# A change to a kernel

A Trainium2 kernel in raw Bass. Each change is traced through the code before it is run; then its result is given, and at the end why.

## The inputs

From the reference program:

~~~python
D_MODEL = 1024
BATCH = 1
SEQ = 1024
DEPTH = 1
D_MIX = D_MODEL
D_CONV = D_MIX // 2
CONV_GROUPS = 8
CONV_WIDTH = 31
D_HGRN = D_MIX - D_CONV
HGRN_HEADS = 4
HGRN_HEAD_DIM = D_HGRN // HGRN_HEADS
HGRN_CHUNK = 64
D_IN = 2 * D_CONV + 4 * D_HGRN
PEER_HEADS = 8
PEER_KEY_DIM = 256
PEER_N_KEYS = 128
PEER_N_EXPERTS = PEER_N_KEYS * PEER_N_KEYS
PEER_TOPK = 16
PEER_BLOCK = 128
EPS = 1e-6
kernel_name = "hybrid_conv_hgrn2_peer_block"
_drawn_inputs = setup_inputs
def setup_inputs(seed: int = 0) -> dict:
    key = jax.random.key(seed)
    ks = jax.random.split(key, 16)
    f32 = jnp.float32
    nrm = lambda k, shp, sc: jax.random.normal(k, shp, f32) * sc
    return {
        "x": jax.random.normal(ks[0], (BATCH, SEQ, D_MODEL), f32),
        "norm_mix_g": 1.0 + nrm(ks[1], (DEPTH, D_MODEL), 0.02),
        "w_in": nrm(ks[2], (DEPTH, D_MODEL, D_IN), D_MODEL ** -0.5),
        "conv_w": nrm(ks[3], (DEPTH, CONV_WIDTH, D_CONV), CONV_WIDTH ** -0.5),
        "conv_b": nrm(ks[4], (DEPTH, D_CONV), 0.02),
        "conv_norm_g": 1.0 + nrm(ks[5], (DEPTH, D_CONV), 0.02),
        "conv_norm_b": nrm(ks[6], (DEPTH, D_CONV), 0.02),
        "hgrn_lb_logits": nrm(ks[7], (DEPTH + 1, D_HGRN), 0.1),
        "hgrn_norm_g": 1.0 + nrm(ks[8], (DEPTH, D_HGRN), 0.02),
        "w_out": nrm(ks[9], (DEPTH, D_MIX, D_MODEL), D_MIX ** -0.5),
        "norm_ffn_g": 1.0 + nrm(ks[10], (DEPTH, D_MODEL), 0.02),
        "peer_w_query": nrm(ks[11], (DEPTH, D_MODEL, PEER_HEADS * PEER_KEY_DIM), D_MODEL ** -0.5),
        "peer_sub_keys": nrm(ks[12], (DEPTH, PEER_HEADS, 2, PEER_N_KEYS, PEER_KEY_DIM // 2),
                             (PEER_KEY_DIM // 2) ** -0.5),
        "peer_u": nrm(ks[13], (DEPTH, PEER_N_EXPERTS, D_MODEL), D_MODEL ** -0.5),
        "peer_v": nrm(ks[14], (DEPTH, PEER_N_EXPERTS, D_MODEL), 0.5),
        "final_norm_g": 1.0 + nrm(ks[15], (D_MODEL,), 0.02),
    }
def setup_inputs(seed=0):
    import zlib
    import numpy as np
    out = dict(_drawn_inputs(seed))
    spreads = {}
    factors = {}
    for name, (base, spread) in spreads.items():
        noise = np.random.default_rng([zlib.crc32(name.encode()), seed]).standard_normal(out[name].shape)
        drawn = base * np.exp(spread * noise) if base else spread * noise
        out[name] = __import__('jax').numpy.asarray(drawn.astype(out[name].dtype))
    for name, factor in factors.items():
        out[name] = (out[name] * factor).astype(out[name].dtype)
    return out
~~~

## The kernel

This version passes the check below. Parts that the changes do not touch are left out, as marked.

~~~python
from contextlib import ExitStack
import concourse.bass as bass
from concourse import mybir
from concourse.bass import IndirectOffsetOnAxis, ds
P = 128
T = 1024
D = 1024
TB = T // P
KC = D // P
HALF = 512
NH = T // HALF
CG = 4
TAPS = 31
PAD = TAPS - 1
# ... lines 15 to 18 left out
HP = 2 * HEADS
NK = 128
TOPK = 16
SEL = HEADS * TOPK
GATHERED = 2
# ... lines 24 to 30 left out
NSTAT = 16
EPS = 1e-6
# ... lines 33 to 35 left out
XS = 16.0
WS = 256.0
BACK = 1.0 / (XS * WS)
# ... lines 39 to 57 left out
class Ring:
# ... lines 59 to 65 left out
    def high(self, act, s, turn):
        act.wait_ge(self.w_in[s], 16 * turn + 16)
        act.activation(self.wh[:, s, :], self.wf[:, s, :], ACT.Copy, scale=WS)
        act.activation(self.wf[:, s, :], self.wf[:, s, :], ACT.Copy, scale=WS).then_inc(self.w_hi, 1)
    def low(self, pool, s, item):
        pool.wait_ge(self.w_hi, item + (self.base + 1))
        pool.tensor_tensor(self.wl[:, s, :], self.wf[:, s, :], self.wh[:, s, :], ALU.subtract).then_inc(self.w_lo, 1)
# ... lines 73 to 80 left out
    def first_low(self, pool):
        if self.base:
            begin(pool, [self.w_lo], self.base)
        for s in range(2):
            self.low(pool, s, s)
# ... lines 86 to 89 left out
class NormSplit:
    def __init__(self, done, turn, src, scaled, small, psum, banks, ident, gain, xh, xl):
        self.first = TB * turn
        self.src, self.scaled, self.psum, self.banks = src, scaled, psum, banks
        self.ident, self.gain, self.xh, self.xl = ident, gain, xh, xl
        self.ss, self.ms, self.rms, self.rstd = (small[:, TB * i:TB * (i + 1)] for i in range(4))
# ... lines 96 to 98 left out
    def signals(sems):
        return [sems(f"norm_{n}") for n in ("sq", "ms", "rms", "rstd", "scaled", "tp", "hi", "lo")]
    def out(self, t, u):
        return slice(4 * u, 4 * u + 4), slice(t * P, (t + 1) * P)
# ... lines 103 to 109 left out
    def root(self, act, t):
        act.wait_ge(self.ms_done, self.first + t + 1)
        act.activation(self.rms[:, t:t + 1], self.ms[:, t:t + 1], ACT.Sqrt).then_inc(self.rms_done, 1)
    def high(self, act, t):
        for u in range(2):
            k, cols = self.out(t, u)
            act.wait_ge(self.tp_done, 2 * (self.first + t) + u + 1)
            act.activation(self.xh[:, k, cols], self.bank(t, u).rearrange("p (k n) -> p k n", k=4),
                           ACT.Copy).then_inc(self.hi_ok, 1)
    def mean(self, dve, t):
        dve.wait_ge(self.sq_done, self.first + t + 1)
        dve.tensor_scalar(self.ms[:, t:t + 1], self.ss[:, t:t + 1], 1.0 / (D * XS * XS), EPS / (XS * XS),
                          ALU.mult, ALU.add).then_inc(self.ms_done, 1)
    def scale(self, dve, t):
        dve.wait_ge(self.rms_done, self.first + t + 1)
        dve.reciprocal(self.rstd[:, t:t + 1], self.rms[:, t:t + 1]).then_inc(self.rstd_done, 1)
        dve.wait_ge(self.rstd_done, self.first + t + 1)
        dve.scalar_tensor_tensor(out=self.scaled[:, t % 3, :], in0=self.src[:, t, :], scalar=self.rstd[:, t:t + 1],
                                 in1=self.gain, op0=ALU.mult, op1=ALU.mult).then_inc(self.scaled_done, 1)
    def low(self, dve, t):
        for u in range(2):
            k, cols = self.out(t, u)
            dve.wait_ge(self.hi_ok, 2 * (self.first + t) + u + 1)
            dve.tensor_tensor(self.xl[:, k, cols], self.bank(t, u).rearrange("p (k n) -> p k n", k=4),
                              self.xh[:, k, cols], ALU.subtract).then_inc(self.lo_ok, 1)
    def transpose(self, pe, t):
        pe.wait_ge(self.scaled_done, self.first + t + 1)
        for u in range(2):
            if t >= 2:
                pe.wait_ge(self.lo_ok, 2 * (self.first + t - 2) + u + 1)
            for j in range(4):
                last = pe.transpose(self.bank(t, u)[:, j * P:(j + 1) * P],
                                    self.scaled[:, t % 3, (4 * u + j) * P:(4 * u + j + 1) * P], self.ident)
            last.then_inc(self.tp_done, 1)
def halves(region):
    return tuple(region[:, 4 * i:4 * i + 4, :].bitcast(F16).rearrange("p a (b n) -> p (a b) n", b=2)
                 for i in range(2))
def hybrid_block(nc, x, const_f, const_b, const_m, const_e, params, mix_g, ffn_g, w_stream, w_v, w_out, w_q,
                 keys, u_t, u_rows, v_t, final_g, out, gates, acts, normed):
    top = ExitStack()
    with top:
        def sb(ctx, name, shape, dt):
            return ctx.enter_context(nc.sbuf_tensor(name, shape, dt))
        def sems(name):
# ... lines 154 to 160 stand in the diff
        lbs = sb(top, "lbs", [P, 8 * CG], F32)
        buffers = (sb(top, "w_ring", [P, 2, D], F32), sb(top, "w_high", [P, 2, D], F16),
                   sb(top, "w_low", [P, 2, D], F16))
        ring_in, ring_q, ring_u = (Ring(sems, label, buffers, base) for label, base in (
            ("w", BASE), ("wq", FOUR), ("u", 0)))
        region_y = sb(top, "region_y", [P, 8, T], F32)
        region_x = sb(top, "region_x", [P, 8, T], F32)
        def param(name):
            return par[:, PAR[name][0]:PAR[name][1]]
        const_in = sems("const_in")
# ... lines 171 to 174 left out
        with ExitStack() as outer:
            spare = sb(outer, "spare_row", [P, D], F32)
            with nc.Block() as blk:
                @blk.sync
                def _(sp):
                    sp.dma_start(cf[:, :], const_f).then_inc(const_in, 16)
                    sp.dma_start(par[:, :], params).then_inc(const_in, 16)
# ... lines 182 to 185 left out
                    sp.wait_ge(const_in, 32)
            region_k = sb(outer, "region_k", [P, 8, T], F32)
            region_w = sb(outer, "region_w", [P, 8, T], F32)
            with ExitStack() as ctx:
                shared = mixer(nc, ctx, sb, sems, norms, psum, x, x_in, gain_in, spare, small, region_x, region_y, region_k, region_w, ident, group_mean,
                               stat, const_b, const_m, param, lbs, ring_in, w_stream, w_v, w_out, acts)
                project_out(nc, ctx, sb, sems, norms, psum, region_x, region_y, region_k, region_w, shared, param, const_e,
                            acts, ident, stat, x, x_in, gain_in, const_in, ffn_g, small, normed, ring_q, q_mm, w_q)
        h_acc = region_x
        xh, xl = halves(region_y)
        rows = sb(top, "rows", [P, GATHERED, 2 * SEL], I32)
# ... lines 197 to 199 left out
        share = sb(top, "share", [P, 3 * T], F32)
# ... lines 201 to 203 left out
        with ExitStack() as ctx:
            select_and_activate(nc, ctx, sb, sems, psum, scores, ident, iota16, const_b, xh, xl, ring_u, u_t,
                                gates, acts, rows, row_gate, dot, normed, u_rows, head)
        with ExitStack() as ctx:
            combine(nc, ctx, sb, sems, psum, h_acc, region_y, buffers, u_rows, v_t, normed, rows, row_gate,
                    dot, small, final_g, out, head)
class Head:
    def __init__(self, sems, scores, gates, acts, v_t, vf, share):
        flat = scores[:, :, :, :].rearrange("p a h n -> p (a h n)")
        size = CPG * TD
        at = flat.shape[1] - 4 * size
        self.vh = flat[:, 0:at].bitcast(BF16).rearrange("p (s c n) -> p s c n", s=2, c=CPG)
        self.gt = flat[:, at:at + 2 * size].rearrange("p (s b c t) -> p s b c t", s=2, c=CPG, t=GT)
        self.at = flat[:, at + 2 * size:at + 4 * size].rearrange("p (s c n) -> p s c n", s=2, c=CPG)
# ... lines 218 to 228 left out
    def weigh(self, dve, g, par, half):
        dve.wait_ge(self.g_in[par], 16 * half + 16 * PIECES)
        dve.wait_ge(self.a_in[par], 16 * half + 16 * PIECES)
        for c in range(CPG):
            a = self.at[:, par, c, :].rearrange("p (b t) -> p b t", t=GT)
            dve.tensor_tensor(a, a, self.gt[:, par, :, c, :], ALU.mult).then_inc(self.w_ok, 1)
    def high_weight(self, act, c):
        act.wait_ge(self.w_ok, c + 1)
        act.activation(self.w_first[0][:, c, :], self.at[:, 0, c, :], ACT.Copy).then_inc(self.w_hi, 1)
    def low_weight(self, pool, c):
        pool.wait_ge(self.w_hi, c + 1)
        pool.tensor_tensor(self.w_first[1][:, c, :], self.at[:, 0, c, :], self.w_first[0][:, c, :],
                           ALU.subtract).then_inc(self.w_lo, 1)
# ... lines 242 to 247 left out
    def load_piece(self, sp, g, i):
# ... lines 249 to 252 left out
        sp.dma_start(self.at[:, g, i, :], self.acts[g, :, i, :]).then_inc(self.a_in[g], 16)
# ... lines 254 to 256 left out
def mixer(nc, ctx, sb, sems, norms, psum, x, x_in, gain_in, spare, small, region_x, y, region_k, region_w, ident, group_mean, stat, const_b, const_m,
# ... lines 258 to 265 left out
    glu = sb(ctx, "glu", [P, CG, PAD + T], F32)
    gte = sb(ctx, "gte", [P, CG, T], F32)
# ... lines 268 to 296 left out
    V_FIRST = 2 * BEFORE_V
# ... lines 298 to 334 left out
    with nc.Block() as blk:
        @blk.sync
        def _(sp):
# ... lines 338 to 354 left out
            def put(j):
                sp.wait_ge(wo_lo, j + 1)
                sp.dma_start(stash[j, :, 0:HALF], wo_h[:, j % 2, :].bitcast(F32)).then_inc(wo_out[j % 2], 16)
                sp.dma_start(stash[KC + j, :, 0:HALF], wo_l[:, j % 2, :].bitcast(F32)).then_inc(wo_out[j % 2], 16)
# ... lines 359 to 374 left out
        def _(pe):
# ... lines 376 to 447 left out
            for n in range(TB):
# ... lines 449 to 483 left out
                pe.matmul(psum[:, C_BANK, :], group_mean, unit(y, n), start=True, stop=True).then_inc(c_mm, 1)
# ... lines 485 to 499 left out
        def _(act):
# ... lines 501 to 515 left out
            def gate(ps, c, h):
                return act.activation(glu[:, ds(c, 1), PAD + h * HALF:PAD + (h + 1) * HALF], ps, ACT.Sigmoid,
                                      scale=BACK)
            def silu_to(buf):
                return lambda ps, c, h: act.activation(buf[:, ds(c, 1), h * HALF:(h + 1) * HALF], ps, ACT.Silu,
                                                       scale=BACK)
# ... lines 522 to 539 left out
            for j in range(V_ITEMS):
# ... lines 541 to 543 left out
                act.activation(wf[:, j % 2, :], wf[:, j % 2, :], ACT.Copy, scale=WS).then_inc(w_hi, 1)
# ... lines 545 to 547 left out
            for t in range(TB):
                act.wait_ge(proj[t % 4], BASE + F[1] + t // 4 + 1)
                act.activation(val[:, t, :], psum[:, t % 4, :], ACT.Copy, scale=BACK).then_inc(proj_out[t % 4], 1)
# ... lines 551 to 554 left out
                act.activation(wo_raw[:, t % 2, :], wo_raw[:, t % 2, :], ACT.Copy, scale=WS).then_inc(wo_hi, 1)
# ... lines 556 to 558 left out
            for c in range(CG):
                act.activation(logf[:, c, :], logf[:, c, :], ACT.Ln, scale=omlb[:, c:c + 1],
                               bias=lb[:, c:c + 1]).then_inc(ln_ok, 1)
# ... lines 562 to 571 left out
            def gates(n):
                _, _, c, cols = gate_half(n)
                act.wait_ge(g_mm, n + 1)
                act.activation(gte[:, c, cols], psum[:, G_BANK, :], ACT.Copy, scale=BACK).then_inc(g_out, 1)
            def levels(n):
# ... lines 577 to 583 left out
                act.activation(k_end, k_end, ACT.Exp, scale=-1.0).then_inc(x_exp, 1)
# ... lines 585 to 595 left out
            def decays(n, first):
# ... lines 597 to 617 left out
                act.activation(k_end_t, bank(2), ACT.Copy).then_inc(kt_ok, 1)
# ... lines 619 to 629 left out
        def _(pool):
            begin(pool, [ring.w_lo, pad_ok, key_ok])
            def low(turn, s, before_v):
                ring.low(pool, s, item(turn, s, before_v))
            pool.memset(glu[:, :, 0:PAD], 0.0).then_inc(pad_ok, 1)
            pool.dma_start(restart[:, :], const_b[:, P * 8:P * 8 + T]).then_inc(restart_in, 16)
# ... lines 636 to 640 left out
            for j in range(V_ITEMS):
                pool.wait_ge(w_hi, BASE + V_FIRST + j + 1)
                pool.tensor_tensor(wvl[:, 2 * j:2 * j + 2, :], wf[:, j % 2, :].rearrange("p (a n) -> p a n", a=2),
                                   wvh[:, 2 * j:2 * j + 2, :], ALU.subtract).then_inc(w_lo, 1)
# ... lines 645 to 647 left out
            for j in range(KC):
                pool.wait_ge(wo_hi, j + 1)
                pool.tensor_tensor(wo_l[:, j % 2, :], wo_raw[:, j % 2, :], wo_h[:, j % 2, :],
                                   ALU.subtract).then_inc(wo_lo, 1)
# ... lines 652 to 654 left out
            for c in range(CG):
                pool.tensor_scalar(key[:, c, :], key[:, c, :], omlb[:, c:c + 1], 1.0,
                                   ALU.mult, ALU.mult).then_inc(key_ok, 1)
# ... lines 658 to 673 left out
        def _(dve):
# ... lines 675 to 679 left out
            dve.tensor_tensor(tmp[1], l0, tmp[0], ALU.subtract).then_inc(lb_step, 1)
            dve.tensor_tensor(tmp[4], l1, tmp[0], ALU.subtract).then_inc(lb_step, 1)
# ... lines 682 to 684 left out
            dve.reciprocal(tmp[0], tmp[5]).then_inc(lb_step, 1)
            dve.wait_ge(lb_step, BASE + 5)
            dve.tensor_tensor(lb, tmp[2], tmp[0], ALU.mult).then_inc(lb_step, 1)
            dve.tensor_tensor(omlb, tmp[3], tmp[0], ALU.mult).then_inc(lb_step, 1)
# ... lines 689 to 697 left out
            def gated(pair, s):
                turn = AS[pair]
                for h in range(NH):
# ... lines 701 to 704 left out
                    dve.scalar_tensor_tensor(out=a, in0=psum[:, b, :], scalar=BACK, in1=a, op0=ALU.mult,
                                             op1=ALU.mult).then_inc(proj_out[b], 1)
# ... lines 707 to 709 left out
            def taps(pair, start, end):
                first = pair * 2 * TAPS
                with dve.Fori(start, end) as tap:
                    for i in range(2):
                        c = 2 * pair + i
                        dve.wait_ge(conv, BASE + 2 * tap + (first + i - 1))
                        dve.scalar_tensor_tensor(out=total(c), in0=glu[:, c, ds(tap, T)],
                                                 scalar=cw[:, ds(tap + c * TAPS, 1)], in1=total(c),
                                                 op0=ALU.mult, op1=ALU.add).then_inc(conv, 1)
# ... lines 719 to 721 left out
            for pair in range(CG // 2):
# ... lines 723 to 725 left out
                for i in range(2):
# ... lines 727 to 729 left out
                    dve.tensor_scalar(total(c), glu[:, c, 0:T], cw[:, c * TAPS:c * TAPS + 1], cbias[:, c:c + 1],
                                      ALU.mult, ALU.add).then_inc(conv, 1)
# ... lines 732 to 739 left out
                for i in range(2):
                    c = 2 * pair + i
                    dve.wait_ge(conv, BASE + first + 2 * PAD + i - 1)
                    dve.scalar_tensor_tensor(out=y[:, c, :], in0=glu[:, c, PAD:PAD + T],
                                             scalar=cw[:, c * TAPS + PAD:c * TAPS + PAD + 1], in1=total(c),
                                             op0=ALU.mult, op1=ALU.add).then_inc(conv, 1)
            dve.wait_ge(restart_in, 16)
            for c in range(CG):
                dve.wait_ge(ln_ok, BASE + c + 1)
                dve.tensor_tensor_scan(logf[:, c, :], restart[:, :], logf[:, c, :], 0.0, ALU.mult,
                                       ALU.add).then_inc(conv, 1)
            begin(dve, [init, x_sub, q_mul, sc_ok, s_ok])
            def exponents(n):
# ... lines 753 to 755 left out
                for l in range(LV):
# ... lines 757 to 759 left out
                    dve.tensor_tensor(seg(lev[l], 2 * hs), bs, ref, ALU.subtract).then_inc(x_sub, 1)
# ... lines 761 to 763 left out
                dve.tensor_tensor(seg(k_end, CHUNK), bs,
                                  bs[:, :, :, CHUNK - 1:CHUNK].to_broadcast([P, CG, P // CHUNK, CHUNK]),
                                  ALU.subtract).then_inc(x_sub, 1)
            def intra(n):
                q_blk = qry[:, :, ds(n * P, P)]
                k_blk = key[:, :, ds(n * P, P)]
                for l in range(LV):
# ... lines 771 to 773 left out
                    dve.tensor_tensor(a, a, seg(k_blk, 2 * hs)[:, :, :, 0:hs], ALU.mult)
                    a = seg(lev[l], 2 * hs)[:, :, :, hs:2 * hs]
                    dve.tensor_tensor(a, a, seg(q_blk, 2 * hs)[:, :, :, hs:2 * hs], ALU.mult).then_inc(q_mul, 1)
                dve.wait_ge(x_exp, BASE + n * (LV + 3) + (LV + 1))
                dve.tensor_tensor(k_end, k_end, k_blk, ALU.mult).then_inc(q_mul, 1)
                dve.wait_ge(x_exp, BASE + n * (LV + 3) + (LV + 2))
                dve.tensor_tensor(q_beg, q_beg, q_blk, ALU.mult).then_inc(q_mul, 1)
# ... lines 781 to 787 left out
            def states(n):
                for c in range(2):
# ... lines 790 to 795 left out
                    for hh in range(CG):
                        last = dve.scalar_tensor_tensor(out=state[1 - c][:, hh, :], in0=state[c][:, hh, :],
                                                        scalar=decay[:, hh, c:c + 1], in1=bank(3 + c)[:, hh, :],
                                                        op0=ALU.mult, op1=ALU.add)
# ... lines 800 to 816 left out
            states(TB - 1)
    return glu, gte, hg_flat, spare, hgrn_gain, wo_in
def project_out(nc, ctx, sb, sems, norms, psum, region_x, y, region_k, region_w, shared, param, const_e, stash, ident, stat,
                x, x_in, gain_in, const_in, ffn_g, small, normed, ring, q_mm, w_q):
    glu, gte, hg_flat, spare, hgrn_gain, wo_in = shared
    h_acc = region_x
    xh, xl = halves(y)
    yh, yl = halves(region_k)
    oh, ol = halves(region_w)
# ... lines 826 to 840 stand in the diff
         "mm", "h_ok", "normed_out"))
    n = NormSplit(norms, 1, h_acc, scaled, small, psum, (0, 1, 2, 3), ident, gain, xh, xl)
    ORDER = [*range(CG, 2 * CG), *range(CG)]
    UNITS = [(c, h) for h in range(NH) for c in ORDER]
    PER_HALF = len(ORDER)
    def at(buf, unit):
        c, h = unit
# ... lines 848 to 862 stand in the diff
                for i, (part, first) in enumerate(((oh, 0), (ol, KC))):
                    sp.dma_start(part[:, k, :].bitcast(F32), stash[first + k.start:first + k.stop, :, 0:HALF].rearrange(
                        "j p n -> p j n")).then_inc(wo_in[i], 16)
            for i in range(TB // 2):
                load_pair(sp, h_acc, x, x_in, i)
                if i == 0:
                    sp.dma_start(gain, ffn_g).then_inc(gain_in, 16)
            ring.first_load(sp, w_q)
            for t in range(GATHERED):
                sp.wait_ge(n.scaled_done, n.first + t + 1)
                sp.dma_start(normed[t, :, :], scaled[:, t, :]).then_inc(normed_out, 16)
# ... lines 874 to 901 stand in the diff
                    pe.wait_ge(ring.w_lo, FOUR + 1)
                    pe.wait_ge(n.lo_ok, 2 * (n.first + TB // 2))
                    pe.wait_ge(h_ok, 2 * TB - 3)
                a = psum[:, EARLY_BANK, :]
                for k in range(start, end):
                    row = slice(k * P, (k + 1) * P)
                    pe.matmul(a, ring.wh[:, 0, row], xh[:, k, 0:HALF], start=(k == 0), stop=False)
                    pe.matmul(a, ring.wh[:, 0, row], xl[:, k, 0:HALF], start=False, stop=False)
# ... lines 910 to 919 stand in the diff
                half = t // (TB // NH)
                rows = slice(t * P, (t + 1) * P)
                if t:
                    pe.wait_ge(low_dve, (half + 1) * CG)
                    pe.wait_ge(low_pool, (half + 1) * CG)
                for h in range(2):
                    i = 2 * t + h
                    cols = slice(h * HALF, (h + 1) * HALF)
                    a = psum[:, 4 + i % 4, :]
                    if i == 2:
                        pe.wait_ge(root_ok, NH)
                    if i >= 4:
                        pe.wait_ge(h_ok, i - 3)
                    for k in ORDER:
                        if i == 0 and k >= CG:
                            pe.wait_ge(low_pool, k - CG + 1)
                        if i == 0 and k < CG:
                            pe.wait_ge(low_dve, k + 1)
                        pe.matmul(a, yh[:, k, rows], oh[:, k, cols], start=(k == ORDER[0]), stop=False)
                        pe.matmul(a, yh[:, k, rows], ol[:, k, cols], start=False, stop=False)
                        last = pe.matmul(a, yl[:, k, rows], oh[:, k, cols], start=False, stop=(k == ORDER[-1]))
                    last.then_inc(o_mm, 1)
                    if i in (1, 2):
                        spreads(PER_HALF + 4 * (i - 1), PER_HALF + 4 * i)
                if t == 2:
                    pe.wait_ge(scaled_ok, len(UNITS))
                if t >= 2:
                    n.transpose(pe, t - 2)
            n.transpose(pe, TB - 2)
            first_query(0, KC // 2)
            n.transpose(pe, TB - 1)
            first_query(KC // 2, KC)
        @blk.scalar
        def _(act):
            g, b = param("conv_g"), param("conv_nb")
            def high(i):
                c, h = UNITS[i]
                hgrn, conv_units = place(i)
                if c >= CG:
                    act.wait_ge(gated_ok, hgrn + 1)
                else:
                    act.wait_ge(silu_ok, conv_units + 1)
                act.activation(at(yh, (c, h)), at(y, (c, h)), ACT.Copy,
                               scale=1.0 if c >= CG else XS).then_inc(hi_ok, 1)
            def shape(i):
                c, h = UNITS[i]
                if c < CG:
# ... lines 967 to 987 stand in the diff
                        high(i - 1)
                high(first + PER_HALF - 1)
            ring.first_high(act)
            for t in range(TB):
                act.wait_ge(h_ok, 2 * t + 2)
                if t == 3:
                    act.wait_ge(normed_out, 16 * GATHERED)
                n.square(act, t)
                n.root(act, t)
                if t == 1:
                    act.wait_ge(low_dve, NH * CG)
                    act.wait_ge(low_pool, NH * CG)
# ... lines 1000 to 1004 left out
        def _(dve):
            def gate(i):
                c, h = UNITS[i]
                if c >= CG:
                    dve.wait_ge(scaled_ok, i + 1)
                    dve.wait_ge(gate_ok, h * CG + c - CG + 1)
                    dve.scalar_tensor_tensor(out=at(y, (c, h)), in0=at(y, (c, h)),
                                             scalar=hgrn_gain[:, c - CG:c - CG + 1], in1=at(gte, (c - CG, h)),
                                             op0=ALU.mult, op1=ALU.mult).then_inc(gated_ok, 1)
            def residual(t):
                dve.wait_ge(x_in[t // 2], 32)
                for h in range(2):
                    i = 2 * t + h
                    dve.wait_ge(o_mm, i + 1)
                    a = h_acc[:, t, h * HALF:(h + 1) * HALF]
                    dve.scalar_tensor_tensor(out=a, in0=psum[:, 4 + i % 4, :], scalar=BACK, in1=a, op0=ALU.mult,
                                             op1=ALU.add).then_inc(h_ok, 1)
            def low(i):
                if UNITS[i][0] < CG:
                    dve.wait_ge(hi_ok, i + 1)
# ... lines 1025 to 1049 stand in the diff
                    if i >= first + 3:
                        low(i - 3)
                for i in range(end - 3, end):
                    low(i)
            for t in range(TB):
                if t:
                    residual(t)
                n.mean(dve, t)
                if t == 0:
                    dve.wait_ge(gain_in, 32)
                n.scale(dve, t)
                if t >= 2:
                    n.low(dve, t - 2)
            n.low(dve, TB - 2)
            n.low(dve, TB - 1)
# ... lines 1065 to 1081 stand in the diff
            ring.first_low(pool)
def queries(nc, ctx, sb, sems, psum, xh, xl, ring, q_mm, w_q, next_ring, u_t, keys, scores):
    wh, wl, w_lo = ring.wh, ring.wl, ring.w_lo
    qh = sb(ctx, "q_high", [P, 2, T], F16)
    ql = sb(ctx, "q_low", [P, 2, T], F16)
    kt = sb(ctx, "kt", [P, HP, NK], F32)
    kh = sb(ctx, "k_high", [P, HP, NK], F16)
    kl = sb(ctx, "k_low", [P, HP, NK], F16)
    q_hi, k_hi, k_lo = sems("qu_q_hi"), sems("qu_k_hi"), sems("qu_k_lo")
# ... lines 1091 to 1097 left out
    with nc.Block() as blk:
# ... lines 1099 to 1108 left out
        def _(pe):
            begin(pe, [s_mm], FOUR)
            def body(pair):
                for s in range(2):
                    pe.wait_ge(w_lo, FOUR + 2 * pair + s + 1)
                    for h in range(NH):
# ... lines 1115 to 1117 left out
                        cols = slice(h * HALF, (h + 1) * HALF)
                        pe.wait_ge(q_ok, FOUR + 4 * pair + (b - 3))
                        for k in range(KC):
                            row = slice(k * P, (k + 1) * P)
# ... lines 1122 to 1126 left out
                for s in range(2):
                    for h in range(NH):
# ... lines 1129 to 1134 left out
                        for j in range(4):
                            tokens = slice(h * HALF + j * P, h * HALF + (j + 1) * P)
# ... lines 1137 to 1145 left out
        def _(act):
            begin(act, [q_hi], FOUR)
            def body(pair, next_high):
                for s in range(2):
                    for h in range(NH):
# ... lines 1151 to 1153 left out
                        act.activation(qh[:, s, h * HALF:(h + 1) * HALF], psum[:, q_bank(pair, b), :], ACT.Copy,
                                       scale=1.0 / WS).then_inc(q_hi, 1)
                        if isinstance(pair, int) and pair == 0 and b == 0:
                            act.wait_ge(k_in, 16)
                            act.activation(kh[:, :, :], kt[:, :, :], ACT.Copy, scale=WS).then_inc(k_hi, 1)
# ... lines 1159 to 1170 left out
        def _(dve):
            begin(dve, [q_ok, s_ok], FOUR)
            def low(pair, s, h):
                b = 2 * s + h
                cols = slice(h * HALF, (h + 1) * HALF)
                dve.wait_ge(q_hi, FOUR + 4 * pair + (b + 1))
                dve.scalar_tensor_tensor(out=ql[:, s, cols], in0=psum[:, q_bank(pair, b), :], scalar=1.0 / WS,
                                         in1=qh[:, s, cols], op0=ALU.mult, op1=ALU.subtract).then_inc(q_ok, 1)
            def body(pair):
                for s in range(2):
                    for h in range(NH):
                        low(pair, s, h)
                        if isinstance(pair, int) and pair == 0 and s == h == 0:
                            dve.wait_ge(k_hi, 1)
                            dve.scalar_tensor_tensor(out=kl[:, :, :], in0=kt[:, :, :], scalar=WS, in1=kh[:, :, :],
                                                     op0=ALU.mult, op1=ALU.subtract).then_inc(k_lo, 1)
                for s in range(2):
                    for h in range(NH):
                        b = 2 * s + h
                        dve.wait_ge(s_mm, FOUR + 4 * pair + (b + 1))
                        dve.tensor_scalar(scores[:, 4 * h:4 * h + 4, ds(2 * pair + s, 1), :].rearrange(
                            "p t a n -> p t (a n)"),
                            psum[:, 4 + b, :].rearrange("p (t n) -> p t n", t=4), BACK, None, ALU.mult).then_inc(
# ... lines 1194 to 1200 left out
def select_and_activate(nc, ctx, sb, sems, psum, scores, ident, iota16, const_b, xh, xl, ring, u_t, gates, acts, rows,
# ... lines 1202 to 1204 left out
    OCT = 8
    LANES = 2
    QUAD = OCT // 2
    ROWS = OCT // LANES
# ... lines 1209 to 1248 left out
    rest = work[:, 0:HP * NK].rearrange("p (h n) -> p h n", h=HP)
# ... lines 1250 to 1256 left out
    picks, parts = (head.share[:, i * T:(i + 1) * T].bitcast(BF16).rearrange("p (a t) -> p a t", a=2)
                    for i in range(2))
    gate = head.share[:, 2 * T:3 * T]
    flat = scores[:, :, :, :].rearrange("p a h n -> p (a h n)")
    at = 4 * D
# ... lines 1262 to 1277 left out
    def slots(eng, pick, lead, spread, between=None, unroll=None, few=None, last=None):
        for j in range(PICK):
            pick(j, j % 2, 0, j)
        for start, end, body in (((1, TB, pick),) if few is None else (
                (1, FEW_TURNS, few), (FEW_TURNS, ALL_TURNS, pick))):
# ... lines 1283 to 1318 left out
    with nc.Block() as blk:
        @blk.sync
        def _(sp):
# ... lines 1322 to 1329 left out
            def spread(s, par, n, j):
# ... lines 1331 to 1349 left out
        def _(pe):
# ... lines 1351 to 1386 left out
            def spread(s, par, n, j):
# ... lines 1388 to 1398 left out
        def _(act):
            def gelu(s, par, h, half):
# ... lines 1401 to 1403 left out
                act.activation(ge[:, par, h * DHALF:(h + 1) * DHALF], psum[:, 2 * par + h, 0:DHALF],
                               ACT.Gelu, scale=BACK).then_inc(a_ge, 1)
            def pick(s, par, n, j, slot=None):
                if n is not None and j == 0:
                    after(act, step, STEPS * n - STEPS + CAND_DONE)
                    act.activation(sc[:, :, :], scores[:, ds(n, 1), :, :].rearrange("p a h n -> p (a h) n"),
                                   ACT.Copy).then_inc(sc_in, 1)
# ... lines 1411 to 1423 left out
            def keep_selection(n):
# ... lines 1425 to 1427 left out
                act.activation(picks[:, :, ds(n * P - P, P)],
                               psum[:, 7, 0:2 * P].rearrange("p (a t) -> p a t", a=2), ACT.Copy).then_inc(tp_ok, 1)
                act.activation(gate[:, ds(n * P - P, P)], psum[:, 7, 2 * P:3 * P], ACT.Copy).then_inc(tp_ok, 1)
            def spread(s, par, n, j):
                half = half_spread(n, j)
                for h in range(2):
# ... lines 1434 to 1439 left out
                    for b in range(2):
                        at = OCT * (o % 4) + 4 * b
                        act.activation(tile[:, u, :, at:at + 4].rearrange("p c t -> p t c"),
                                       psum[:, 4 + 2 * r + b, :].rearrange("p (t c) -> p t c", t=4),
                                       ACT.Copy).then_inc(g_ok, 1)
# ... lines 1445 to 1452 left out
        def _(pool):
# ... lines 1454 to 1473 left out
            def gather(group, index, slot, tile, used):
# ... lines 1475 to 1477 left out
                pool.tensor_copy(step_rows[:, index, :],
                                 rows[:, tile, ds(SLOT_ROWS * group - SEL * tile, SLOT_ROWS)]).then_inc(step_ok, 1)
                pool.wait_ge(step_ok, 2 * group + 1)
# ... lines 1481 to 1487 left out
            def spread(s, par, n, j, tile=0):
# ... lines 1489 to 1506 left out
        def _(dve):
            def take(group, slot, seen, tile):
# ... lines 1509 to 1514 left out
                dve.wait_ge(row_used, SLOT_ROWS * group + SLOT_ROWS)
# ... lines 1516 to 1605 left out
            def octet(n, o):
# ... lines 1607 to 1616 left out
                dve.tensor_tensor(hot[:, r, 3], hot[:, r, 1], per_token(parts[:, 1, tokens]),
                                  ALU.mult).then_inc(hot_ok, 1)
            def keep(n):
# ... lines 1620 to 1625 left out
                dve.tensor_copy(rows[:, n, :], rowf[:, :, :].rearrange("p i k -> p (i k)")).then_inc(pre, 1)
# ... lines 1627 to 1641 left out
            dve.tensor_copy(parts[:, 0, :], gate).then_inc(pre, 1)
            dve.wait_ge(pre, 2 * GATHERED + 2)
            dve.tensor_tensor(parts[:, 1, :], gate, parts[:, 0, :], ALU.subtract).then_inc(pre, 1)
# ... lines 1645 to 1664 left out
def combine(nc, ctx, sb, sems, psum, h_acc, region_y, buffers, u_rows, v_t, normed, rows, row_gate, dot,
# ... lines 1666 to 1670 left out
    vh, gt, at = head.vh, head.gt, head.at
# ... lines 1672 to 1677 left out
    PHASE = GROUPS // 2
    U_ONE, V_FIRST = 5, 5
    V_ONE, V_LAST = SEL // PHASE, SEL // PHASE - V_FIRST
# ... lines 1681 to 1685 left out
    CHUNKS_U, CHUNKS_V = ((0, 3), (3, 6), (6, 8), (8, 10)), ((0, 3), (3, 6), (6, 9), (9, 11))
# ... lines 1687 to 1706 left out
    TILES = [*range(GATHERED, TB - 1), *range(GATHERED), TB - 1]
    SHARE_LAST, EARLY_TAKES = (2, 2, 2, 2, 1, 0), 2
    ss, rms, rstd = (small[:, TB * i:TB * (i + 1)] for i in range(3))
# ... lines 1710 to 1742 left out
    with nc.Block() as blk:
# ... lines 1744 to 1769 left out
        def _(pe):
            def body(g, par, half, of_u):
                if is_first(g):
                    pe.wait_ge(w_lo, CPG)
                    for c in range(CPG):
                        pe.wait_ge(v_hi, c + 1)
                        for o in range(BANKS):
                            rows, cols = where(o)
                            pe.matmul(psum[:, o, :], wh[0][:, c, rows], vh[:, 0, c, cols], start=(c == 0), stop=False)
                            pe.matmul(psum[:, o, :], wl[0][:, c, rows], vh[:, 0, c, cols], start=False, stop=False)
                    for o in range(BANKS):
                        rows, cols = where(o)
# ... lines 1782 to 1792 left out
                for o in range(BANKS if is_first(g) else 0, O):
                    rows, cols = where(o)
# ... lines 1795 to 1805 left out
        def _(act):
            def body(g, par, half, of_u):
                after(act, y_mm, O * g - O)
                for what, c in split_order(g):
                    if at_switch(g) and (what, c) == ("v", CPG - 1):
                        act.wait_ge(dot_ok, PHASE)
                        act.activation(dot[:, 1, :], dot[:, 1, :], ACT.Gelu, scale=1.0 / XS).then_inc(gelu_ok, 1)
                    if what == "v":
                        act.wait_ge(v_in[c], 16 * g + 16)
                        act.activation(vh[:, par, c, :], vf[c], ACT.Copy).then_inc(v_hi, 1)
                    else:
# ... lines 1817 to 1820 left out
                        act.activation(wh[par][:, c, :], at[:, par, c, :], ACT.Copy).then_inc(w_hi, 1)
            act.activation(dot[:, 0, :], dot[:, 0, :], ACT.Gelu, scale=1.0 / XS).then_inc(gelu_ok, 1)
            groups(act, body)
            for i, t in enumerate(TILES):
# ... lines 1825 to 1831 left out
                act.activation(rms[:, t:t + 1], ss[:, t:t + 1], ACT.Sqrt, scale=1.0 / D,
                               bias=EPS).then_inc(rms_ok, 1)
        @blk.gpsimd
        def _(pool):
            def body(g, par, half, of_u):
                def low_v(c):
                    pool.wait_ge(v_hi, CPG * g + (c + 1))
                    pool.tensor_tensor(vl[:, par, c, :], vf[c], vh[:, par, c, :],
                                       ALU.subtract).then_inc(v_lo, 1)
                def low_w(c):
                    pool.wait_ge(w_hi, CPG * g + (c + 1))
                    pool.tensor_tensor(wl[par][:, c, :], at[:, par, c, :], wh[par][:, c, :],
                                       ALU.subtract).then_inc(w_lo, 1)
# ... lines 1845 to 1862 left out
                def gather(i):
                    start, end = (CHUNKS_U if of_u else CHUNKS_V)[i]
# ... lines 1865 to 1868 left out
                    for j in range(start, end):
                        kind = (PLAN_U if of_u else PLAN_V)[j][0]
                        at = column(of_u, j)
                        pool.indirect_dma_start(row[j], None, u_rows if kind == "u" else v_rows,
                                                IndirectOffsetOnAxis(step_rows[:, par, at:at + 1], 0)).then_inc(
# ... lines 1874 to 1910 left out
        def _(dve):
            def take(g, j, of_u):
# ... lines 1913 to 1915 left out
                if kind == "u":
                    dve.scalar_tensor_tensor(out=row[j], in0=row[j], scalar=1.0, in1=acc[1], op0=ALU.mult,
                                             op1=ALU.mult, accum_out=dots[:, k:k + 1]).then_inc(row_used, 1)
# ... lines 1919 to 1921 left out
                else:
                    if kind == "one":
                        tile, at = 1, V_ONE * g + (k - V_ONE * PHASE)
                    elif of_u:
                        tile, at = 0, V_FIRST * g + k
                    else:
                        tile, at = 0, V_LAST * g + (k + (V_FIRST - V_LAST) * PHASE)
                    dve.scalar_tensor_tensor(out=acc[tile], in0=row[j], scalar=weight[:, tile, ds(at, 1)],
                                             in1=acc[tile], op0=ALU.mult, op1=ALU.add).then_inc(row_used, 1)
            def finish(i):
                t = TILES[i]
                dve.wait_ge(rms_ok, i + 1)
                dve.reciprocal(rstd[:, t:t + 1], rms[:, t:t + 1]).then_inc(rs_ok, 1)
# ... lines 1935 to 1992 left out
def _layout(i):
# ... lines 1994 to 2005 left out
    stat = (belongs / size).transpose(2, 1, 0).reshape(P, 2 * CG * NSTAT)
# ... lines 2007 to 2059 left out
~~~

## The check

Each version is built for the chip and then run in the instruction-level simulator with its race detector on. The run must end, and the outputs must be finite and agree with the reference within bounds. A version can fail by a data race, a semaphore race, a deadlock, NaN or inf, wrong values, a read of memory that it has not written, or a refusal by the build. The simulator fills memory that was never written with NaN and refuses most reads of bytes that still belong to an earlier tile. The race detector takes semaphore waits and drains, with what follows from them, as order. Queue order serves between TensorE's matmuls and transposes, except in the row-tile case below; on another engine it does not order a compute instruction's write after an earlier compute instruction's read, whatever the distance. It also counts as data races, when nothing orders them, two engines on one PSUM bank and 32-partition quadrant, reads included; two matmuls from different row tiles of one tiling mode into one bank and quadrant; and two Pool instructions in which different Q7 cores both read or both write the same 16 partitions, the cores being counted from each operand's start partition. A wait on an engine's compute instruction covers its earlier compute instructions. Most reads of SBUF or PSUM bytes last written under another tensor's name are refused, padding included.

## Change 1, to the kernel above

~~~diff
--- before.py
+++ after.py
@@ -154,7 +154,7 @@
             return top.enter_context(nc.semaphore(name))
         psum = top.enter_context(nc.psum_tensor("psum", [P, 8, HALF], F32))
         cf = sb(top, "cf", [P, 3 * P + TOPK], F32)
-        ident, group_mean, stat = cf[:, 0:P], cf[:, P:2 * P], cf[:, 2 * P:3 * P]
+        ident, group_mean, stat = cf[:, 0:P], cf[:, P:2 * P], cf[:, 2 * P:3 * P + TOPK]
         iota16 = cf[:, 3 * P:3 * P + TOPK]
         par = sb(top, "par", [P, NPAR], F32)
         small = sb(top, "small", [P, 4 * TB], F32)
@@ -826,15 +826,12 @@
     sq_hgrn, sq_conv = region_k[:, 0:CG, :], region_k[:, CG:2 * CG, :]
     scaled = hg_flat[:, :].rearrange("p (s n) -> p s n", s=3)
     gain = spare[:, :]
-    spread = glu[0:NSTAT, 0, 0:2 * CG * P].rearrange("p (c n) -> p c n", n=P)
-    rstd = glu[0:NSTAT, 1, 0:T]
-    PARTS = [slice(32 * i, 32 * i + NSTAT) for i in range(3)]
-    ROWS = PARTS[-1].stop
-    spread_16 = glu[0:ROWS, 2, 0:CG * P].bitcast(BF16).rearrange("p (c n) -> p c n", n=P)
-    parts = glu[0:ROWS, 3, 0:HALF // 2].bitcast(BF16)
-    rest = glu[0:NSTAT, 3, HALF // 2:HALF // 2 + HALF]
-    middle = glu[0:NSTAT, 2, CG * P:CG * P + HALF // 2].bitcast(BF16)
-    part_ok, cleared = sems("po_part"), sems("po_cleared")
+    QUARTERS = HALF // P
+    QUARTER = P // QUARTERS
+    TILES = [slice(QUARTER * q, QUARTER * (q + 1)) for q in range(QUARTERS)]
+    ROWS = [slice(QUARTER * q, QUARTER * q + NSTAT) for q in range(QUARTERS)]
+    spread = glu[:, 0, 0:2 * CG * P].rearrange("p (c n) -> p c n", n=P)
+    rstd = glu[:, 1, 0:NH * P].rearrange("p (h t) -> p h t", h=NH)
     (stat_mm, root_ok, rstd_ok, spread_mm, scaled_ok, gated_ok, gate_ok, silu_ok, hi_ok, low_dve, low_pool, o_mm,
      h_ok, normed_out) = (sems(f"po_{n}") for n in (
          "stat_mm", "root", "rstd", "spread_mm", "scaled", "gated", "gate", "silu", "hi", "low_dve", "low_pool",
@@ -848,15 +845,19 @@
         return buf[:, c, h * HALF:(h + 1) * HALF]
     def squares(c, h):
         if c >= CG:
-            return at(sq_hgrn, (c - CG, h))
+            return at(sq_hgrn, (c - CG, h)).rearrange("p (q t) -> p q t", q=QUARTERS)
         u = NH * c + h
         return sq_conv[:, :, u * P:(u + 1) * P]
+    def spread_out(i):
+        return psum[:, 0:QUARTERS, (i % 4) * P:(i % 4 + 1) * P]
+    def quarters(ap):
+        return ap.rearrange("p (q t) -> p q t", q=QUARTERS)
     def place(i):
         return sum(c >= CG for c, _ in UNITS[:i]), sum(c < CG for c, _ in UNITS[:i])
     with nc.Block() as blk:
         @blk.sync
         def _(sp):
-            for rows in PARTS:
+            for rows in ROWS:
                 sp.dma_start(glu[rows, 0, 0:2 * CG * P], const_e).then_inc(const_in, 16)
             for half in range(2):
                 k = slice(half * KC // 2, (half + 1) * KC // 2)
@@ -874,28 +875,24 @@
             sp.wait_ge(normed_out, 16 * GATHERED)
         @blk.tensor
         def _(pe):
-            def stats(h, start, end):
-                for c in range(start, end):
-                    last = pe.matmul(psum[0:NSTAT, 6 + h, :], stat[:, c * NSTAT:(c + 1) * NSTAT], squares(c, h),
-                                     start=(c == 0), stop=(c == 2 * CG - 1))
-                if end == 2 * CG:
-                    last.then_inc(stat_mm, 1)
+            def stats(h):
+                for c in range(2 * CG):
+                    for q, tile in enumerate(TILES):
+                        last = pe.matmul(psum[tile, 6 + h, 0:P], stat[:, c * NSTAT:c * NSTAT + QUARTER],
+                                         squares(c, h)[:, q, :], start=(c == 0), stop=(c == 2 * CG - 1))
+                last.then_inc(stat_mm, 1)
             def spreads(start, end):
                 for i in range(start, end):
                     c, h = UNITS[i]
                     pe.wait_ge(rstd_ok, h + 1)
                     if i >= 4:
                         pe.wait_ge(scaled_ok, i - 3)
-                    if h == 0:
-                        pe.matmul(psum[:, i % 4, :], spread[:, c, :], rstd[:, 0:HALF], start=True,
-                                  stop=True).then_inc(spread_mm, 1)
-                    else:
-                        pe.wait_ge(cleared, 2)
-                        pe.wait_ge(part_ok, 5)
-                        pe.matmul(psum[:, i % 4, :], spread_16[:, c, :], parts, start=True,
-                                  stop=True).then_inc(spread_mm, 1)
-            stats(0, 0, 2 * CG)
-            stats(1, 0, CG + 1)
+                    for q, rows in enumerate(ROWS):
+                        last = pe.matmul(spread_out(i)[:, q, :], spread[rows, c, :], rstd[rows, h, :],
+                                         start=True, stop=True)
+                    last.then_inc(spread_mm, 1)
+            for h in range(NH):
+                stats(h)
             def first_query(start, end):
                 if start == 0:
                     begin(pe, [q_mm], FOUR)
@@ -910,10 +907,8 @@
                     last = pe.matmul(a, ring.wl[:, 0, row], xh[:, k, 0:HALF], start=False, stop=(k == KC - 1))
                 if end == KC:
                     last.then_inc(q_mm, 1)
-            pe.wait_ge(const_in, 80)
-            spreads(0, 4)
-            stats(1, CG + 1, 2 * CG)
-            spreads(4, PER_HALF)
+            pe.wait_ge(const_in, 96)
+            spreads(0, PER_HALF)
             for i in range(2):
                 pe.wait_ge(wo_in[i], 16 * (KC // 2) + 16 * 2)
             for t in range(TB):
@@ -967,21 +962,15 @@
                     act.wait_ge(scaled_ok, i + 1)
                     act.activation(at(y, (c, h)), at(y, (c, h)), ACT.Silu, scale=g[:, c:c + 1],
                                    bias=b[:, c:c + 1]).then_inc(silu_ok, 1)
+            for c in range(CG):
+                act.activation(at(gte, (c, 0)), at(gte, (c, 0)), ACT.Silu).then_inc(gate_ok, 1)
             for h in range(NH):
                 act.wait_ge(stat_mm, h + 1)
-                act.activation(rstd[:, h * HALF:(h + 1) * HALF], psum[0:NSTAT, 6 + h, :], ACT.Sqrt,
-                               bias=EPS).then_inc(root_ok, 1)
+                act.activation(rstd[:, h, :], psum[:, 6 + h, 0:P], ACT.Sqrt, bias=EPS).then_inc(root_ok, 1)
+            for c in range(CG):
+                act.activation(at(gte, (c, 1)), at(gte, (c, 1)), ACT.Silu).then_inc(gate_ok, 1)
+            for h in range(NH):
                 first = h * PER_HALF
-                for c in range(CG):
-                    act.activation(at(gte, (c, h)), at(gte, (c, h)), ACT.Silu).then_inc(gate_ok, 1)
-                act.wait_ge(stat_mm, NH)
-                if h == 1:
-                    one = rstd[:, HALF:T]
-                    act.wait_ge(rstd_ok, 2)
-                    act.wait_ge(cleared, 2)
-                    act.activation(parts[PARTS[0], :], one, ACT.Copy).then_inc(part_ok, 1)
-                    act.wait_ge(part_ok, 2)
-                    act.activation(parts[PARTS[1], :], rest, ACT.Copy).then_inc(part_ok, 1)
                 for i in range(first, first + PER_HALF):
                     shape(i)
                     if i > first:
@@ -1025,25 +1014,15 @@
                     dve.scalar_tensor_tensor(out=at(yl, UNITS[i]), in0=at(y, UNITS[i]), scalar=XS,
                                              in1=at(yh, UNITS[i]), op0=ALU.mult, op1=ALU.subtract).then_inc(
                                                  low_dve, 1)
-            dve.memset(glu[0:ROWS, 2, 0:CG * P], 0.0)
-            dve.memset(glu[0:ROWS, 3, 0:HALF // 2], 0.0).then_inc(cleared, 1)
-            dve.wait_ge(cleared, 1)
-            dve.wait_ge(const_in, 80)
-            for rows in PARTS:
-                last = dve.tensor_copy(glu[rows, 2, 0:CG * P].bitcast(BF16), glu[rows, 0, 0:2 * CG * P])
-            last.then_inc(cleared, 1)
             for h in range(NH):
-                if h == 0:
-                    dve.wait_ge(root_ok, 1)
-                    dve.reciprocal(rstd[:, 0:HALF], rstd[:, 0:HALF]).then_inc(rstd_ok, 1)
-                else:
-                    dve.wait_ge(root_ok, 2)
-                    dve.reciprocal(rstd[:, HALF:T], rstd[:, HALF:T]).then_inc(rstd_ok, 1)
+                dve.wait_ge(root_ok, h + 1)
+                dve.reciprocal(rstd[:, h, :], rstd[:, h, :]).then_inc(rstd_ok, 1)
+                if h == 1:
                     residual(0)
                 first, end = h * PER_HALF, (h + 1) * PER_HALF
                 for i in range(first, end):
                     dve.wait_ge(spread_mm, i + 1)
-                    dve.tensor_tensor(at(y, UNITS[i]), at(y, UNITS[i]), psum[:, i % 4, :],
+                    dve.tensor_tensor(quarters(at(y, UNITS[i])), quarters(at(y, UNITS[i])), spread_out(i),
                                       ALU.mult).then_inc(scaled_ok, 1)
                     if i > first:
                         gate(i - 1)
@@ -1065,17 +1044,6 @@
         @blk.gpsimd
         def _(pool):
             for i, unit in enumerate(UNITS):
-                if i == PER_HALF:
-                    one = rstd[:, HALF:T]
-                    pool.wait_ge(low_pool, CG)
-                    pool.wait_ge(rstd_ok, 2)
-                    pool.wait_ge(part_ok, 1)
-                    pool.tensor_tensor(rest, one, parts[PARTS[0], :], ALU.subtract).then_inc(part_ok, 1)
-                    pool.wait_ge(part_ok, 2)
-                    pool.tensor_copy(middle, rest).then_inc(part_ok, 1)
-                    pool.wait_ge(part_ok, 4)
-                    pool.tensor_tensor(parts[PARTS[2], :], rest, middle, ALU.subtract).then_inc(part_ok, 1)
-                    pool.wait_ge(part_ok, 5)
                 if unit[0] >= CG:
                     pool.wait_ge(hi_ok, i + 1)
                     pool.tensor_tensor(at(yl, unit), at(y, unit), at(yh, unit), ALU.subtract).then_inc(low_pool, 1)
~~~

### Trace

1. Hunks in order.
- `stat` widens to `cf[:, 2*P:3*P+TOPK]`, 144 columns, and now covers `iota16`.
- `spread` and `rstd` become 128-partition views of `glu[:, 0]` and `glu[:, 1, 0:256]`. `QUARTERS`=4, `QUARTER`=32. `spread_16`, `parts`, `rest`, `middle`, `part_ok` and `cleared` go.
- `squares` returns `[p, q, t]`. New `spread_out(i)` = `psum[:, 0:4, (i%4)*128:(i%4+1)*128]` and `quarters`. `const_e` is loaded four times, into `ROWS`.
- `stats(h)` becomes column-tiled matmuls into `psum[tile, 6+h, 0:P]`. `spreads` becomes four row-tiled matmuls into banks 0 to 3. Both `stats` calls come first.
- TensorE waits `const_in` 96 in place of 80, then runs `spreads(0, PER_HALF)`.
- ScalarE order becomes gate Silu h=0, both Sqrt, gate Silu h=1, then shape/high. The part copies go.
- The VectorE memsets and copies go. The multiply reads `spread_out(i)`.
- The Pool part arithmetic goes.

2. Is `stat` in range and written? For c=7 the slice is `stat[:, 112:144]`, which is `cf` columns 368 to 400. The width of `cf` is 3·128+16=400, so the slice ends exactly at the edge. `sp.dma_start(cf[:, :], const_f)` writes all 400 columns under the name `cf`. Output rows 16 to 31 of each tile collect the next channel's `stat` columns, or `iota16` at c=7. Those are weights 1/size and presumably 0 to 15, applied to squares, so the sums are non-negative and Sqrt with EPS and the reciprocal stay finite. The construction of `iota16` is left out.

3. Does `const_in` 96 add up? Two loads give 32. The old code added three loads for 80, and four loads give 32+64=96. The wait takes the full count, so no partial sum meets it. Removed with the VectorE block is `dve.wait_ge(const_in, 80)`, and VectorE no longer reads `glu[:, 0]`. TensorE reads only `spread[rows]`, partitions 0–15, 32–47, 64–79 and 96–111, which are the four destinations.

4. Do the `stats` groups clear each other's bits? Tile q writes partitions 32q to 32q+31 of bank 6+h, with `start=(c == 0)`. The Trainium skill, PSUM — Partial Sum Buffer, states that groups in different quadrants of one bank are independent and that different column tiles may use one bank together. All four share the full 128-row contraction, so no row tiles are involved. `psum[:, 6+h, 0:P]` is written on all 128 partitions before the Sqrt, which waits `stat_mm` h+1. Token 128q+t lands at partition 32q+stat, column t. For conv units `sq_conv[:, :, u*P:(u+1)*P][:, q, :]` flattens in the same q-major order as the old whole operand.

5. Are the `spreads` operands legal? `spread[rows, c, :]` and `rstd[rows, h, :]` both start at partition 32q with K=16, so the row tile is 0, 32, 64 or 96. The output is `psum[:, q, cols]`, 128 partitions by 128 fp32, inside one bank. Row tile q always writes bank q, so within `spreads` no two row tiles share a bank. `start=True, stop=True` clears bits only, and the other column slots keep their data. How the builder treats fp32 operands at start partition 96 is not in the printed lines, and nothing is concluded from it.

6. What do the banks look like over time? Before the change, unit i owned bank `i % 4` whole. The wait `pe.wait_ge(scaled_ok, i - 3)` for i≥4 meant that VectorE had finished unit i−4, the previous reader of that same bank. Now every unit writes all four banks on all four quadrants, and only the columns differ:
- i=0: banks 0–3, columns 0:128. Wait: `rstd_ok` ≥ 1.
- i=1: banks 0–3, columns 128:256. Wait: `rstd_ok` ≥ 1 only.
- i=2, 3: columns 256:384 and 384:512, with the same single wait.
- i=4: columns 0:128. Wait: `scaled_ok` ≥ 1.
- i=7: columns 384:512. Wait: `scaled_ok` ≥ 4.
- i=15: columns 384:512. Waits: `rstd_ok` ≥ 2, `scaled_ok` ≥ 12.

7. Is VectorE's read of unit 0 ordered against TensorE's write of unit 1? VectorE runs `dve.wait_ge(spread_mm, i + 1)` and then `tensor_tensor(..., spread_out(i), ALU.mult)`. At i=0 it waits `spread_mm` ≥ 1 and reads banks 0–3, columns 0:128, on all partitions. After raising `spread_mm` to 1, TensorE goes straight to i=1 and writes banks 0–3, columns 128:256. TensorE has no wait on `scaled_ok` for i<4. VectorE's wait of 1 does not cover matmuls of i=1, 2 or 3. No chain joins the two: `rstd_ok` ≥ 1 comes from the reciprocal, which precedes the read. The same PSUM page states that a different address in the same bank and quadrant still collides, and that guarding has to go by bank and quadrant. The check counts two engines on one bank and quadrant as a data race. The bytes are disjoint, but the pair of accesses is unordered on every schedule.

8. Does the race persist in later trips? At i=5 TensorE waits `scaled_ok` ≥ 2, covering units 0 and 1, while VectorE may be reading units 2, 3 or 4 from the same banks. At i=15 the wait of 12 leaves units 12 to 14 open. Within each half, every unit after the first repeats the conflict.

9. Banks 6 and 7. ScalarE reads bank 6 after `stat_mm` ≥ 1 while `stats(1)` writes bank 7, a different bank. The output projection writes bank 6 at i=2 and bank 7 at i=3, both after `pe.wait_ge(root_ok, NH)`, which covers both Sqrt reads. That wait closes this pair.

10. What goes with the removed waits?
- `act.wait_ge(stat_mm, NH)` stood before `high` overwrote `yh` in `region_k`, which holds the squares. The new Sqrt loop waits `stat_mm` 2 before any `high`, so ScalarE stays covered.
- Pool and VectorE write `yl` after `hi_ok`, which inherits that order.
- The Pool waits on `low_pool`, `rstd_ok` and `part_ok` guarded only the deleted part tensors.
- `gate_ok` still counts 1–4 for h=0 and 5–8 for h=1, matching `h*CG + c - CG + 1`.

11. Can the new order deadlock? ScalarE's Silu needs nothing, and its Sqrt needs `stat_mm`, which TensorE raises before any wait. VectorE raises `rstd_ok` 1, then multiplies units 0–7. `low` needs `hi_ok`, which follows `scaled_ok` and `gated_ok`. At h=1 the reciprocal raises `rstd_ok` 2 before `residual(0)`, which needs `o_mm` 1 and 2. TensorE raises those at i=0 and i=1, ahead of `spreads(8, 12)`. The chain has no cycle.

12. SBUF neighbours. The reciprocal on `rstd[:, 1, :]` touches columns 128:256 of `glu[:, 1]`, while spreads 0–7 read columns 0:128, so they are disjoint. The in-place Silu on `gte` half 1 is read by VectorE only after `gate_ok`.

13. Weighing. Ranges, semaphore totals, accumulation flags and the token layout agree, and no cycle appears. A builder refusal of the tiled fp32 matmuls is possible but not shown by any printed line. The fault of step 7 is certain: VectorE's read of `spread_out(0)` and TensorE's writes of `spread_out(1)` touch banks 0–3 on the same quadrants with no wait between them. The forecast is a data race, reported as a PSUM bank conflict at the start of `spreads(0, PER_HALF)`.

Verdict before the run: it fails with a data race (chance of passing: 4 in 100).

### Result

The version failed with a data race.

~~~text
PsumBankConflict: PSUM bank conflict (core 0): DVE READ(psum) and the earlier PE WRITE(psum) both use PSUM bank 0, partitions 0-31, and nothing orders them: the earlier instruction is PE instruction #1717 and engine DVE is only synchronized with PE instructions through #1708.
Prior Instruction I-3316 :  PE Matmult wait:S[po_rstd]>=1 out=[dt.float32@psum_set+384:[[4096, 128], [1, 128]]] in=[dt.float32@glu_set+1054:[[4216, 16], [1, 128]], dt.float32@glu_set+896:[[4216, 16], [1, 128]]] start_tensor_calc=True stop_tensor_calc=True tile_size=(32, 128) tile_position=(0, 0) 
Current Instruction I-4072 : DVE TensorTensor wait:S[po_spread_mm]>=1 out=[dt.float32@region_y_set+4096:[[8192, 128], [1, 512]]] in=[dt.float32@region_y_set+4096:[[8192, 128], [1, 512]], dt.float32@psum_set:[[4096, 128], [512, 4], [1, 128]]] op=AluOpType.mult  update:S[po_scaled]++1
~~~

## Trying a fix

Step 7 found this fault. The DVE READ is I-4072, unit 0's multiply after `po_spread_mm` 1; the PE WRITE is I-3316, #1717, row tile (0, 0) at column 384, so unit 3. DVE is synchronized only through #1708. Each unit must wait for the previous unit's multiply.

~~~diff
--- before.py
+++ after.py
@@ -886,6 +886,6 @@
                     c, h = UNITS[i]
                     pe.wait_ge(rstd_ok, h + 1)
-                    if i >= 4:
-                        pe.wait_ge(scaled_ok, i - 3)
+                    if i:
+                        pe.wait_ge(scaled_ok, i)
                     for q, rows in enumerate(ROWS):
                         last = pe.matmul(spread_out(i)[:, q, :], spread[rows, c, :], rstd[rows, h, :],
~~~

Unit i now writes banks 0 to 3 only after the multiply of unit i-1 has raised `scaled_ok` to i, which closes every pair of step 8. The new risk is a deadlock. At i=9 the wait needs unit 8's multiply, behind `residual(0)`, whose `o_mm` 1 and 2 come before `spreads(8, 12)`; the gate and low waits need only finished units. Numbers or tiled operands hidden behind the race remain the smaller risk. Chance of passing: 87 in 100.

The patched version passed the check.

The pass confirms that a wait per unit closes the conflict and deadlocks nowhere; the patched version was not run on a chip. It cures the fault. It gives up the overlap of one unit's matmuls with the previous unit's multiply, so the four column slots no longer serve as a ring. Another place is the VectorE side: reads held until all four slots are written, and TensorE held until all four are read.

## Why change 1 failed

The rule comes from the Trainium skill, PSUM — Partial Sum Buffer: two engines must not use one bank and quadrant unordered, even at different columns. In the earlier kernel unit i owned bank `i % 4` whole, so `pe.wait_ge(scaled_ok, i - 3)` covered that bank's last reader.

A chip would be harmed where the accesses overlap: the same page reports status 1004 and mostly wrong data for colliding reads (not run here).

The trace in hindsight. Step 7 decided it, on step 6's table of waits. Steps 7 and 13 led with unit 1's write, while the message names unit 3's, which step 7 also listed as uncovered. The later conflicts of step 8 have the same cause, and the wait per unit removes them.

Step 2 guessed at the left-out `iota16`, and steps 5 and 13 left the builder's handling of the tiled fp32 matmuls open. The build accepted them. The patched version keeps both sets of matmuls and the `stat` slice, and it passed, so its values in the simulator were finite and in bounds. Step 11's argument that no cycle appears carries over to the stricter wait, since the run ended.

To carry over. When a change moves PSUM slots from one bank each to column ranges of shared banks, recheck the ring waits by bank and quadrant. Any two accesses by different engines to one bank and quadrant must be ordered, one way or the other, including those of the first trips that have no ring wait.
